# A change to a kernel

A Trainium2 kernel in raw Bass for eight cores. Each change is traced through the code before it is run; then its result is given, and at the end why.

## The inputs

From the reference program:

~~~python
D_MODEL = 2048
BATCH = 2
SEQ = 4096
DEPTH = 2
DEC_BATCH = 16
DEC_SEQ = 16
PAST_LEN = 2048
CHUNK = 64
N_MIXERS = 2
N_CONV_LAYERS = (DEPTH + 1) // 2
N_ATTN_LAYERS = DEPTH // 2
CONV_WIDTH = 31
CONV_STATE = CONV_WIDTH - 1
HEAD_DIM = 64
N_HEADS = D_MODEL // HEAD_DIM
N_KV_HEADS = N_HEADS // 8
GROUP = N_HEADS // N_KV_HEADS
QKV_DIM = (N_HEADS + 2 * N_KV_HEADS) * HEAD_DIM
WINDOW = 128
WIN_CHUNKS = WINDOW // CHUNK
BAND = WINDOW + CHUNK
N_BUCKETS = 32
MAX_DISTANCE = 128
D_FF = -(-8 * D_MODEL // (3 * 256)) * 256
EPS = 1e-6
kernel_name = "streaming_conformer_swa_sink_hybrid_step"
def setup_inputs(seed: int = 0) -> dict:
    key = jax.random.key(seed)
    ks = jax.random.split(key, 32)
    def nrm(k, shape, scale):
        return jax.random.normal(k, shape, jnp.float32) * scale
    D = D_MODEL
    return {
        "x_prompt": nrm(ks[0], (BATCH, SEQ, D), 1.0),
        "x_sample": nrm(ks[1], (DEC_BATCH, DEC_SEQ, D), 1.0),
        "c_prompt": nrm(ks[2], (BATCH, D), 1.0),
        "c_sample": nrm(ks[3], (DEC_BATCH, D), 1.0),
        "state_conv": nrm(ks[4], (N_CONV_LAYERS, DEC_BATCH, CONV_STATE, D), 0.5),
        "cache_win_k": nrm(ks[5], (N_ATTN_LAYERS, DEC_BATCH, WINDOW, N_KV_HEADS, HEAD_DIM), 1.0),
        "cache_win_v": nrm(ks[6], (N_ATTN_LAYERS, DEC_BATCH, WINDOW, N_KV_HEADS, HEAD_DIM), 1.0),
        "w_mod": nrm(ks[7], (DEPTH, D, 6 * D), 0.5 * D ** -0.5),
        "b_mod": nrm(ks[8], (DEPTH, 6 * D), 0.02),
        "norm_mix": 1.0 + nrm(ks[9], (DEPTH, D), 0.02),
        "norm_ffn": 1.0 + nrm(ks[10], (DEPTH, D), 0.02),
        "w_pw1": nrm(ks[11], (N_CONV_LAYERS, D, 2 * D), D ** -0.5),
        "b_pw1": nrm(ks[12], (N_CONV_LAYERS, 2 * D), 0.02),
        "w_dw": nrm(ks[13], (N_CONV_LAYERS, CONV_WIDTH, D), CONV_WIDTH ** -0.5),
        "b_dw": nrm(ks[14], (N_CONV_LAYERS, D), 0.02),
        "conv_ln_g": 1.0 + nrm(ks[15], (N_CONV_LAYERS, D), 0.02),
        "conv_ln_b": nrm(ks[16], (N_CONV_LAYERS, D), 0.02),
        "w_pw2": nrm(ks[17], (N_CONV_LAYERS, D, D), D ** -0.5),
        "b_pw2": nrm(ks[18], (N_CONV_LAYERS, D), 0.02),
        "w_qkv": nrm(ks[19], (N_ATTN_LAYERS, D, QKV_DIM), D ** -0.5),
        "b_qkv": nrm(ks[20], (N_ATTN_LAYERS, QKV_DIM), 0.02),
        "w_o": nrm(ks[21], (N_ATTN_LAYERS, N_HEADS * HEAD_DIM, D), (N_HEADS * HEAD_DIM) ** -0.5),
        "b_o": nrm(ks[22], (N_ATTN_LAYERS, D), 0.02),
        "attn_sinks": nrm(ks[23], (N_ATTN_LAYERS, N_HEADS), 1.0),
        "rel_bias_table": nrm(ks[24], (N_HEADS, N_BUCKETS), 0.5),
        "w_gu": nrm(ks[25], (DEPTH, D, 2 * D_FF), D ** -0.5),
        "w_down": nrm(ks[26], (DEPTH, D_FF, D), D_FF ** -0.5),
        "norm_out": 1.0 + nrm(ks[27], (D,), 0.02),
    }
~~~

## The kernel

This version passes the check below. Parts that the changes do not touch are left out, as marked.

~~~python
import numpy as np
# ... lines 2 to 8 stand in the diff
AF = mybir.ActivationFunctionType
ALU = mybir.AluOpType
D = 2048
KC = 16
DFF = 5632
NFF = 44
SEQ = 4096
NCORES = 8
# ... lines 17 to 23 stand in the diff
VO = {}
_o = 0
for _n, _c in [("bmod", 192), ("nmix", 32), ("nffn", 32), ("bpa", 16), ("bpg", 16), ("bdw", 16), ("lng", 16),
               ("lnb", 16), ("bpw2", 16), ("bq", 16), ("bkd", 4), ("bo", 16), ("nout", 16)]:
    VO[_n] = _o
    _o += _c
NVEC = _o
def t5_bucket_np(rel):
    nb = 16
    max_exact = 8
    ret = np.where(rel > 0, nb, 0)
    n = np.abs(rel)
    nf = np.maximum(n, 1).astype(np.float32)
# ... lines 37 to 45 stand in the diff
        self.sem = es.enter_context(nc.semaphore(name))
        self.n = 0
        self.last = None
        self.marked = True
        self.seen = {}
    def emit(self, inst):
        self.last = inst
        self.marked = False
        return inst
    def tick(self):
        if not self.marked:
            self.n += 1
            self.last.then_inc(self.sem, 1)
            self.marked = True
        return (self.sem, self.n)
    def wait(self, *ts):
        for t in ts:
            if t is None:
                continue
            sem, v = t
            if v <= 0:
                continue
            k = id(sem)
            if self.seen.get(k, 0) >= v:
                continue
# ... lines 71 to 77 stand in the diff
    cT = dt_in("cT", (128, KC, 3))
    flag_d = dt_in("flag", (128, 1))
    stT = dt_in("stT", (2, D, 30))
    ckT = dt_in("ckT", (2, 4, 128, 128))
# ... lines 82 to 93 stand in the diff
    wqkv = dt_in("wqkv", (10, 128, KC, 256))
    wo = dt_in("wo", (8, 128, KC, 256))
    wgu = dt_in("wgu", (88, 128, KC, 256))
    wdn = dt_in("wdn", (96, 128, GRP, 256))
    yT = dt_out("yT", (D, NQ))
    ucT = dt_out("ucT", (D, 62))
    cs_head = dt_out("cs_head", (2, D, 14))
    kp_o = dt_out("kp_o", (128, 256))
    vp_o = dt_out("vp_o", (128, 256))
# ... lines 103 to 121 stand in the diff
        CTs = sb("CTs", (128, KC, 3), F32)
        SCT = sb("SCT", (128, KC, 3), BF16)
        UFs = sb("UFs", (128, 2, 62), F32)
        ESK = sb("ESK", (1, 2, 32), BF16)
# ... lines 126 to 129 left out
        EPSC = sb("EPSC", (128, 1), F32)
        PS = [es.enter_context(nc.psum_tensor(f"ps{i}", [128, 512], F32)) for i in range(8)]
        def carve(raw, off, shape, dtype):
            n = int(np.prod(shape[1:]))
            bs = 2 if dtype == BF16 else 4
            v = raw[:, off:off + n * bs].bitcast(dtype)
            if len(shape) == 3:
                v = v.rearrange("p (a b) -> p a b", b=shape[2])
            elif len(shape) == 4:
# ... lines 139 to 145 stand in the diff
        BKVB = carve(UBraw, 33792 + 2048, (128, 512), F32)
        XP = carve(SCR, 0, (128, KC, 32), F32)
        RSTD = carve(SCR, 2048, (128, NH), F32)
        T1 = carve(SCR, 6912, (128, NH), F32)
        T1B = carve(SCR, 16640, (128, NH), F32)
        SQ = carve(SCR, 11776, (128, 2, NH), BF16)
        SG = carve(SCR, 16640, (128, 2, 512), F32)
        TMPE = carve(SCR, 20736, (128, 512), F32)
# ... lines 154 to 167 stand in the diff
        RDEN = carve(HBraw, 28672, (128, 2, 256), F32)
        OHS = carve(HBraw, 30720, (128, 255), F32)
        TBT = carve(HBraw, 31744, (128, 32), F32)
        PE = Eng(nc, nc.tensor, "s_pe", es)
        ACT = Eng(nc, nc.scalar, "s_act", es)
        DVE = Eng(nc, nc.vector, "s_dve", es)
        SP = Eng(nc, nc.sync, "s_sp", es)
        POOL = Eng(nc, nc.gpsimd, "s_pool", es)
        ld_sem = es.enter_context(nc.semaphore("ld"))
        ld2_sem = es.enter_context(nc.semaphore("ld2"))
        st_sem = es.enter_context(nc.semaphore("st"))
# ... lines 179 to 185 stand in the diff
            cnt[id(sem)] = cnt.get(id(sem), 0) + 1
            return (sem, 16 * cnt[id(sem)])
        def mm(out, lhsT, rhs, start, stop, **kw):
            return PE.emit(nc.tensor.matmul(out, lhsT=lhsT, rhs=rhs, start=start, stop=stop, **kw))
        def act(out, in_, func, **kw):
            return ACT.emit(nc.scalar.activation(out=out, in_=in_, func=func, **kw))
        def barrier():
            ts = [PE.tick(), ACT.tick(), DVE.tick()]
# ... lines 194 to 208 stand in the diff
        for b in range(16):
            wblock(f"mod0_{b}", wmod, b, KC)
# ... lines 211 to 220 stand in the diff
                wblock("kv_v", wqkv, 9, KC)
                for b in range(8):
                    wblock(f"q_{b}", wqkv, b, KC)
                for b in range(8):
                    wblock(f"wo_{b}", wo, b, KC)
            ngrp = (NFF + GRP - 1) // GRP
            for G in range(ngrp):
                j0, j1 = G * GRP, min(NFF, (G + 1) * GRP)
                for j in range(j0, j1):
                    wblock(f"gu{li}_{j}", wgu, 44 * li + j, KC)
                    if li == 0:
                        wblock(f"mod1_{j}", wmod, 48 + j, KC)
                        if j == NFF - 1:
                            for b in range(NFF, 48):
# ... lines 235 to 259 stand in the diff
        dma(SP, XP, xv[:, :, 0:32], ld_sem)
# ... lines 261 to 267 stand in the diff
            dma(SP, cs_head[b], stT[b, :, 16:30], st_sem)
        for b in range(2):
            dma(SP, ks_o[b, 0:112, :], ck[b, 16:128, :], st_sem)
            dma(SP, vs_o[b, 0:112, :], cv[b, 16:128, :], st_sem)
        DVE.wait(t_ld)
        ACT.wait(t_ld)
# ... lines 274 to 310 stand in the diff
            for (a, b_, bi) in [(0, 1152, 0), (1152, 1168, 1), (1168, 1184, 2)]:
                a2, b2 = max(lo, a + off if False else a), min(hi, b_)
                if a2 < b2:
                    out.append((a2, b2, bi))
            return out
        def rms_modulate(li, which, with_pre, part="all", banks=None):
# ... lines 317 to 319 left out
            tiles = [(c0, 512), (512, 1024), (1024, NH)]
            banks = banks or [PS[5], PS[6], PS[7]]
            for c in (range(KC) if part != "apply" else []):
# ... lines 323 to 328 left out
                PE.wait(ta)
# ... lines 330 to 332 left out
            if part != "apply":
                tp = PE.tick()
                ACT.wait(tp)
# ... lines 336 to 338 left out
                DVE.wait(ta)
# ... lines 340 to 347 left out
            DVE.wait(td)
            ACT.wait(td)
            tprev = [None, None]
            for c in range(KC):
# ... lines 352 to 357 left out
                ACT.wait(td)
                for (a, b_, bi) in SEGH:
                    a2 = max(a, c0)
                    act(HB[:, c, a2:b_], Tc[:, a2:b_], AF.Identity, scale=AM[:, c, bi:bi + 1],
                        bias=MOD[:, li, sh0 + c, bi:bi + 1])
                tprev[c % 2] = ACT.tick()
        rms_modulate.sq_free = [None, None]
        def resid_epilogue(bank, ncols, n, xlo, gsrc, bvec):
            ACT.wait(resid_epilogue.tfree)
            for (a, b_, bi) in segs(xlo, xlo + ncols):
                if bvec is None:
                    act(TMPE[:, a - xlo:b_ - xlo], bank[:, a - xlo:b_ - xlo], AF.Identity, scale=gsrc[:, n, bi:bi + 1])
                else:
                    act(TMPE[:, a - xlo:b_ - xlo], bank[:, a - xlo:b_ - xlo], AF.Identity,
                        scale=gsrc[:, n, bi:bi + 1], bias=bvec[:, n, bi:bi + 1])
            ta = ACT.tick()
            DVE.wait(ta)
            DVE.emit(nc.vector.tensor_tensor(out=X[:, n, xlo:xlo + ncols], in0=X[:, n, xlo:xlo + ncols],
                                             in1=TMPE[:, 0:ncols], op=ALU.add))
# ... lines 377 to 388 stand in the diff
                slot, bi = ring_use(f"{wname}_{b}")
                for h in range(2):
                    n = 2 * b + h
                    for (xlo, ncols) in tiles:
                        bank = PS[kk % 2]
                        PE.wait(bfree[kk % 2])
                        for k in range(KC):
                            mm(bank[:, 0:ncols], slot[:, k, 128 * h:128 * h + 128], rhs_of(k, xlo, ncols), k == 0, k == KC - 1)
                        tp = PE.tick()
                        ACT.wait(tp)
                        resid_epilogue(bank, ncols, n, xlo, MOD[:, li, gch:gch + 16, :], G1B)
                        bfree[kk % 2] = ACT.tick()
                        kk += 1
                ring_release(bi)
        def ffn(li, xlo_all, tiles):
# ... lines 404 to 411 left out
            for G in range(ngrp):
# ... lines 413 to 442 left out
                for b in range(8):
                    slot, bi = ring_use(f"dn{li}_{G}_{b}")
                    for h in range(2):
                        n = 2 * b + h
                        for (xlo, ncols) in tiles:
                            bank = PS[6 + dk % 2]
# ... lines 449 to 452 left out
                            tp = PE.tick()
                            ACT.wait(tp)
                            resid_epilogue(bank, ncols, n, xlo, MOD[:, li, gch:gch + 16, :], None)
                            dfree[dk % 2] = ACT.tick()
                            dk += 1
                    ring_release(bi)
        rms_modulate(0, 0, True, part="stats", banks=[PS[1], PS[2], PS[3]])
# ... lines 460 to 479 stand in the diff
                ba, bgt = PS[kk % 2], PS[2 + kk % 2]
                PE.wait(afree[kk % 2], gfree[kk % 2])
                for k in range(KC):
                    mm(ba[:, 0:ncols], slot[:, k, 0:128], HB[:, k, a:b_], k == 0, k == KC - 1)
                tpa = PE.tick()
                for k in range(KC):
# ... lines 486 to 641 stand in the diff
            dma(POOL, KT[:, :, 1152 + 144 * b:1152 + 144 * b + 128], ckT[b].rearrange("g p k -> p g k"), ld2_sem)
            t_c = dma(POOL, VTM[:, 18 + 2 * b, :], cv[b], ld2_sem)
        SP.wait(*tb)
        t_b = dma(SP, BKVB[:, :], bkv_d.partition_broadcast(128), ld_sem)
        tilesK = [(0, 512), (512, 512), (1024, 160)]
        slot, bi = ring_use("kv_k")
        kfree = [None, None]
        kk = 0
        def ktcol(xlo):
            return xlo if xlo < 1152 else (1280 if xlo < 1168 else 1424)
        for g in range(4):
            for (xlo, ncols) in tilesK:
                bank = PS[kk % 2]
# ... lines 655 to 660 left out
                ACT.wait(tp)
# ... lines 662 to 673 left out
        def tm_out(slot_, which, items):
            nonlocal so
            for (hcol, rows, dst) in items:
# ... lines 677 to 681 left out
                DVE.wait(tp, kv_t[so % 2])
# ... lines 683 to 686 left out
                SP.wait(td)
                kv_t[so % 2] = dma(SP, dst, KVST[0:rows, so % 2, :], kvst_sem[so % 2])
# ... lines 689 to 693 left out
        slot, bi = ring_use("kv_v")
        vfree = [None, None]
        vchunks = [(32 + 64 * i, 128 if i < 17 else 64, i) for i in range(18)] + [(32 + 1152, 16, 19), (32 + 1168, 16, 21)]
        for vi, (hcol, rows, vs) in enumerate(vchunks):
# ... lines 698 to 701 left out
            tp = PE.tick()
            DVE.wait(tp)
            DVE.emit(nc.vector.tensor_tensor(out=VTM[0:rows, vs, :], in0=bank[0:rows, 0:256], in1=BKVB[0:rows, 256:512],
                                             op=ALU.add))
            if vs < 2:
                mr = 128 if vs == 0 else 64
                tq = DVE.tick()
                DVE.wait(tq)
                DVE.emit(nc.vector.tensor_scalar_mul(out=VTM[0:mr, vs, :], in0=VTM[0:mr, vs, :], scalar1=FLAG[0:mr, 0:1]))
            vfree[vi % 2] = DVE.tick()
        tm_out(slot, 1, [(32 + 1024, 64, vp_o[0:64, :]), (32 + 1088, 64, vp_o[64:128, :]),
# ... lines 713 to 719 stand in the diff
        for b in range(8):
            slot, bi = ring_use(f"q_{b}")
            for h in range(2):
                n = 2 * b + h
                for (xlo, ncols) in tilesQ:
                    bank = PS[kk % 2]
# ... lines 726 to 729 left out
                    tp = PE.tick()
                    ACT.wait(tp)
                    act(QT[:, n, xlo - 128:xlo - 128 + ncols], bank[:, 0:ncols], AF.Identity,
                        bias=VTs[:, VO["bq"] + n:VO["bq"] + n + 1])
                    qfree[kk % 2] = ACT.tick()
# ... lines 735 to 741 stand in the diff
        t3 = dma(SP, ES64[:, :], sinks_d.partition_broadcast(128), ld_sem)
        ACT.wait(t3)
        act(ES64[:, :], ES64[:, :], AF.Exp)
        ta = ACT.tick()
        DVE.wait(ta)
# ... lines 747 to 754 left out
        barrier()
        for kt, (j0, nj) in enumerate([(0, 128), (128, 64)]):
# ... lines 757 to 760 left out
            DVE.wait(tp)
# ... lines 762 to 768 left out
            PE.wait(td)
        barrier()
# ... lines 771 to 776 left out
        for g in range(4):
            DVE.wait(PE.tick())
            for par in range(2):
                for b3 in range(3):
                    DVE.emit(nc.vector.tensor_copy(
                        out=PT[64:65, 3 * par + b3, 256:512].rearrange("o (a q) -> o a q", q=64),
# ... lines 783 to 789 stand in the diff
                qcol, nq, keys, par = its[i]
                b3 = (gi + i) % 3
                pp = slice(64 * par, 64 * par + 64)
                bS = PS[b3]
                PE.wait(sfree[b3])
                for kt, (kcol, vs, nk, msk) in enumerate(keys):
                    mm(bS[0:nk, 256 * kt:256 * kt + 4 * nq], KT[pp, g, kcol:kcol + nk], QT[pp, 4 * g:4 * g + 4, qcol:qcol + nq],
                       True, True, tile_position=(64 * par, 0))
# ... lines 798 to 812 left out
            def S_exp(i):
# ... lines 814 to 816 left out
                ACT.wait(st[("b", i)], ptfree.get(pb))
# ... lines 818 to 844 left out
            def PV_ln(i):
# ... lines 846 to 850 left out
                if nq == 64:
                    ACT.wait(tp, ofree[b2])
                    act(RDEN[pp, b2, 0:4 * nq], bO[pp, 256:256 + 4 * nq], AF.Ln)
                else:
                    DVE.wait(tp, ofree[b2])
# ... lines 856 to 863 left out
                ACT.wait(ta)
# ... lines 865 to 882 left out
            for i in range(n_it):
# ... lines 884 to 887 left out
                    S_bias(i + 2)
                PV_ln(i)
                PV_mult(i)
                if nxt:
# ... lines 892 to 907 stand in the diff
        for c in range(KC):
            ACT.wait(sqf[c % 2])
            act(SQ[:, c % 2, 32:NH], X[:, c, :], AF.Square)
            ta = ACT.tick()
            PE.wait(ta)
# ... lines 913 to 915 left out
        tp = PE.tick()
        ACT.wait(tp)
        for ti, (a, n_) in enumerate(tilesF):
            act(RSTD[:, 32 + a:32 + a + n_], banks[ti][:, 0:n_], AF.Sqrt, bias=EPSC[:, 0:1], scale=1.0 / D)
        ta = ACT.tick()
        DVE.wait(ta)
        DVE.emit(nc.vector.reciprocal(out=RSTD[:, 160:NH], in_=RSTD[:, 160:NH]))
        td = DVE.tick()
        barrier()
        YS = carve(SCR, 11776, (128, 2, NQ), F32)
        y_t = [None, None]
        for c in range(KC):
# ... lines 928 to 932 left out
            SP.wait(td)
            y_t[c % 2] = dma(SP, yT[128 * c:128 * c + 128, :], YS[:, c % 2, :], yst_sem[c % 2])
        SP.wait(y_t[0], y_t[1], uf_t[0], uf_t[1], kv_t[0], kv_t[1], (st_sem, 16 * cnt[id(st_sem)]))
    return nc
_NC_CACHE = {}
def _host_inputs(inp):
# ... lines 939 to 946 left out
    b_qkv = f(inp["b_qkv"])[0]
    b_pw1 = f(inp["b_pw1"])[0]
    bkd = np.stack([np.concatenate([b_qkv[2048 + 64 * g:2048 + 64 * g + 64]] * 2) for g in range(4)])
    rows = [f(inp["b_mod"]).reshape(192, 128), f(inp["norm_mix"]).reshape(32, 128), f(inp["norm_ffn"]).reshape(32, 128),
            b_pw1[:D].reshape(16, 128), b_pw1[D:].reshape(16, 128), f(inp["b_dw"]).reshape(16, 128),
            f(inp["conv_ln_g"]).reshape(16, 128), f(inp["conv_ln_b"]).reshape(16, 128), f(inp["b_pw2"]).reshape(16, 128),
            b_qkv[:2048].reshape(16, 128), bkd, f(inp["b_o"]).reshape(16, 128), f(inp["norm_out"]).reshape(16, 128)]
# ... lines 954 to 960 stand in the diff
    ohrel[bk, np.arange(255)] = 1.0
    def tile_w(W, nl):
        N = W.shape[1]
        return np.ascontiguousarray(W.reshape(nl, KC, 128, N // 256, 256).transpose(0, 3, 2, 1, 4).reshape(nl * (N // 256), 128, KC, 256))
    w_dn = f(inp["w_down"])
    wdn_t = np.zeros((2, 6, 8, 128, GRP, 256), np.float32)
    for li in range(2):
        for G in range(6):
            j0, j1 = G * GRP, min(NFF, (G + 1) * GRP)
            blk = w_dn[li, j0 * 128:j1 * 128, :].reshape(j1 - j0, 128, 8, 256)
# ... lines 971 to 979 stand in the diff
    }
    maps = []
    for i in range(NCORES):
# ... lines 983 to 985 left out
        lo = t0 - 160
# ... lines 987 to 997 left out
        kk = ckc[2 * i:2 * i + 2]
# ... lines 999 to 1039 left out
~~~

## The check

Each version is built for the chip and then run in the instruction-level simulator with its race detector on. The run must end, and the outputs must be finite and agree with the reference within bounds. A version can fail by a data race, a semaphore race, a deadlock, NaN or inf, wrong values, a read of memory that it has not written, or a refusal by the build. The simulator fills memory that was never written with NaN and refuses most reads of bytes that still belong to an earlier tile.

## Change 1, to the kernel above

~~~diff
--- before.py
+++ after.py
@@ -2,7 +2,7 @@
 import concourse.bass as bass
 import concourse.mybir as mybir
 from concourse.bass_utils import run_bass_kernel_spmd
-from contextlib import ExitStack, suppress
+from contextlib import ExitStack
 F32 = mybir.dt.float32
 BF16 = mybir.dt.bfloat16
 U8 = mybir.dt.uint8
@@ -17,7 +17,8 @@
 EPS = 1e-6
 NX = 1184
 NH = 1216
-NU = 1276
+NU = 1280
+NS = 4
 NQ = 1056
 NKT = 1440
 GRP = 8
@@ -37,9 +38,6 @@
     large = max_exact + (np.log(nf / max_exact) / np.float32(np.log(128 / max_exact)) * (nb - max_exact)).astype(np.int32)
     large = np.minimum(large, nb - 1)
     return ret + np.where(n < max_exact, n, large)
-STOP = None
-class _StopBuild(Exception):
-    pass
 class Eng:
     def __init__(self, nc, eng, name, es):
         self.e = eng
@@ -71,7 +69,7 @@
             self.e.wait_ge(sem, v)
             self.seen[k] = v
 def build_nc():
-    nc = bass.Bass("TRN2", target_bir_lowering=False)
+    nc = bass.Bass("TRN2", target_bir_lowering=False, dynamic_dma_scratch_size=8192)
     dt_in = lambda n, s: nc.dram_tensor(n, list(s), F32, kind="ExternalInput").ap()
     dt_out = lambda n, s: nc.dram_tensor(n, list(s), F32, kind="ExternalOutput").ap()
     xT = dt_in("xT", (D, NH))
@@ -82,12 +80,12 @@
     ck = dt_in("ck", (2, 128, 256))
     cv = dt_in("cv", (2, 128, 256))
     vecsT = dt_in("vecsT", (128, NVEC))
-    wdwT = dt_in("wdwT", (128, 31 * 16))
+    wdwP = dt_in("wdwP", (128, 512))
     bkv_d = dt_in("bkv", (1, 512))
     ohrel = dt_in("ohrel", (32, 255))
     tableT = dt_in("tableT", (32, 32))
     sinks_d = dt_in("sinks", (1, 32))
-    identf = dt_in("identf", (128, 128))
+    m4_d = dt_in("m4", (128, 32))
     wmod = dt_in("wmod", (96, 128, KC, 256))
     wpw1 = dt_in("wpw1", (16, 128, KC, 256))
     wpw2 = dt_in("wpw2", (8, 128, KC, 256))
@@ -103,19 +101,20 @@
     ks_o = dt_out("ks_o", (2, 128, 256))
     vs_o = dt_out("vs_o", (2, 128, 256))
     es = ExitStack()
-    with es, suppress(_StopBuild):
+    with es:
         sb = lambda n, s, d: es.enter_context(nc.sbuf_tensor(n, list(s), d))
         X = sb("X", (128, KC, NX), F32)
         HBraw = sb("HBraw", (128, KC * NH * 2), U8)
-        UBraw = sb("UBraw", (128, KC * NU * 2), U8)
-        RING = sb("RING", (128, 3, KC, 256), BF16)
+        UBraw = sb("UBraw", (128, KC * NX * 2), U8)
+        RING = sb("RING", (128, NS, KC, 256), BF16)
         SCR = sb("SCR", (128, 23808), U8)
         VTs = sb("VTs", (128, NVEC), F32)
         MOD = sb("MOD", (128, 2, 96, 3), F32)
         AM = sb("AM", (128, KC, 3), F32)
         G1B = sb("G1B", (128, KC, 3), F32)
-        IDB = sb("IDB", (128, 128), BF16)
-        IDF = sb("IDF", (128, 128), F32)
+        M4F = sb("M4F", (128, 32), F32)
+        M4 = sb("M4", (128, 32), BF16)
+        ONESF = sb("ONESF", (128, 128), F32)
         ONESB = sb("ONESB", (128, 128), BF16)
         FLAG = sb("FLAG", (128, 1), F32)
         FLAGB = sb("FLAGB", (128, 64), BF16)
@@ -139,7 +138,10 @@
                 v = v.rearrange("p (a b c) -> p a b c", b=shape[2], c=shape[3])
             return v
         HB = carve(HBraw, 0, (128, KC, NH), BF16)
-        UB = carve(UBraw, 0, (128, KC, NU), BF16)
+        U = carve(UBraw, 0, (128, 2, NU), BF16)
+        U4 = carve(UBraw, 5120, (128, 2, 4, NU), BF16)
+        STB = carve(UBraw, 25600, (128, KC, 60), BF16)
+        ZS = carve(UBraw, 0, (128, KC, NX), BF16)
         QT = carve(UBraw, 0, (128, KC, NQ), BF16)
         ACTR = carve(UBraw, 0, (128, 16, NX), BF16)
         KVST = carve(UBraw, 33792, (128, 2, 256), F32)
@@ -154,14 +156,14 @@
         KT = carve(SCR, 0, (128, 4, NKT), BF16)
         VTM = carve(SCR, 11520, (128, 22, 256), BF16)
         YST = carve(SCR, 0, (128, 2, NQ), F32)
-        Z = carve(HBraw, 0, (128, KC, 416), F32)
-        ZB = carve(HBraw, 26624, (128, 2, 416), BF16)
-        ZSQ = carve(HBraw, 28288, (128, 2, 416), BF16)
-        MEAN = carve(SCR, 0, (128, 416), F32)
-        MSQ = carve(SCR, 1664, (128, 416), F32)
-        RSC = carve(SCR, 3328, (128, 416), F32)
-        WDW = carve(SCR, 4992, (128, 31, 16), F32)
-        DG = carve(SCR, 7168, (128, 2, 31, 128), BF16)
+        Z = X
+        ACCZ = carve(SCR, 0, (128, NX), F32)
+        ACC2 = carve(SCR, 4736, (128, NX), F32)
+        SQT = carve(SCR, 9472, (128, 2, 416), F32)
+        TMP2 = carve(SCR, 9472, (128, 2, 512), F32)
+        DG = carve(SCR, 13568, (128, 2, 32, 32), BF16)
+        SGC = carve(SCR, 17664, (128, 2, 512), F32)
+        WP = carve(SCR, 21760, (128, 512), F32)
         BIAS = carve(HBraw, 0, (128, 4, 2, 512), F32)
         PT = carve(HBraw, 16384, (128, 6, 512), BF16)
         SS = carve(HBraw, 22528, (128, 3, 512), F32)
@@ -179,7 +181,8 @@
         kvst_sem = [es.enter_context(nc.semaphore(f"kvst{i}")) for i in range(2)]
         uf_sem = [es.enter_context(nc.semaphore(f"uf{i}")) for i in range(2)]
         yst_sem = [es.enter_context(nc.semaphore(f"yst{i}")) for i in range(2)]
-        slot_sem = [es.enter_context(nc.semaphore(f"slot{i}")) for i in range(3)]
+        slot_sem = [es.enter_context(nc.semaphore(f"slot{i}")) for i in range(NS)]
+        xr_sem = [[es.enter_context(nc.semaphore(f"xr{t}_{q}")) for q in range(4)] for t in range(3)]
         cnt = {}
         def dma(engw, out, in_, sem):
             engw.e.dma_start(out=out, in_=in_).then_inc(sem, 16)
@@ -194,15 +197,6 @@
             for e in (PE, ACT, DVE):
                 e.wait(*ts)
             return ts
-        def checkpoint(stage):
-            if STOP == stage:
-                barrier()
-                SP.wait(PE.tick(), ACT.tick(), DVE.tick())
-                POOL.wait(PE.tick())
-                for sem in [st_sem, ld_sem, ld2_sem] + uf_sem + kvst_sem + yst_sem + slot_sem:
-                    if cnt.get(id(sem)):
-                        SP.wait((sem, 16 * cnt[id(sem)]))
-                raise _StopBuild()
         plan = []
         def wblock(name, Wt, blk, nk):
             plan.append((name, nk, 256, Wt[blk, :, 0:nk, :]))
@@ -211,10 +205,14 @@
         for c in range(16):
             wblock(f"pw1_{c}", wpw1, c, KC)
             wblock(f"mod0_{16 + c}", wmod, 16 + c, KC)
-        for b in range(32, 48):
-            wblock(f"mod0_{b}", wmod, b, KC)
+            if c % 2 == 1:
+                wblock(f"mod0_{32 + c // 2}", wmod, 32 + c // 2, KC)
         for b in range(8):
             wblock(f"pw2_{b}", wpw2, b, KC)
+            if b >= 3:
+                wblock(f"mod0_{37 + b}", wmod, 37 + b, KC)
+        for b in range(45, 48):
+            wblock(f"mod0_{b}", wmod, b, KC)
         for li in range(2):
             if li == 1:
                 wblock("kv_k", wqkv, 8, KC)
@@ -235,25 +233,22 @@
                                 wblock(f"mod1_{b}", wmod, 48 + b, KC)
                 for b in range(8):
                     wblock(f"dn{li}_{G}_{b}", wdn, (li * 6 + G) * 8 + b, j1 - j0)
-        ring = {"next_pf": 0, "next_use": 0, "free": [None, None, None], "load": {}, "hold": None}
-        def ring_prefetch(i):
-            name, nk, ncols, src = plan[i]
-            s = i % 3
-            POOL.wait(ring["free"][s])
-            if ring["hold"] is not None and name == "kv_k":
-                POOL.wait(*ring["hold"])
-            ring["load"][i] = dma(POOL, RING[:, s, 0:nk, 0:ncols], src, slot_sem[s])
+        ring = {"use": 0, "load": {}}
+        def ring_prefetch(i, after=None):
+            if i < len(plan):
+                name, nk, ncols, src = plan[i]
+                POOL.wait(after)
+                ring["load"][i] = dma(POOL, RING[:, i % NS, 0:nk, 0:ncols], src, slot_sem[i % NS])
         def ring_use(name):
-            i = ring["next_use"]
+            i = ring["use"]
             assert plan[i][0] == name, (plan[i][0], name)
-            while ring["next_pf"] <= min(i + 2, len(plan) - 1):
-                ring_prefetch(ring["next_pf"])
-                ring["next_pf"] += 1
             PE.wait(ring["load"][i])
-            ring["next_use"] += 1
-            return RING[:, i % 3], i
+            ring["use"] += 1
+            return RING[:, i % NS], i
         def ring_release(i):
-            ring["free"][i % 3] = PE.tick()
+            ring_prefetch(i + NS, PE.tick())
+        for i in range(NS):
+            ring_prefetch(i)
         xv = xT.rearrange("(c p) t -> p c t", p=128)
         for q in range(4):
             dma(SP, X[:, 4 * q:4 * q + 4, :], xv[:, 4 * q:4 * q + 4, 32:NH], ld_sem)
@@ -261,7 +256,8 @@
         dma(SP, CTs[:], cT, ld_sem)
         dma(SP, FLAG[:], flag_d, ld_sem)
         dma(SP, VTs[:], vecsT, ld_sem)
-        dma(SP, IDF[:], identf, ld_sem)
+        dma(SP, M4F[:], m4_d, ld_sem)
+        dma(SP, WP, wdwP, ld_sem)
         t_ld = (ld_sem, 16 * cnt[id(ld_sem)])
         stv = stT.rearrange("b (c p) w -> b p c w", p=128)
         for b in range(2):
@@ -274,37 +270,31 @@
         DVE.emit(nc.vector.memset(ONESB[:], 1.0))
         DVE.emit(nc.vector.memset(ONE1[:], 1.0))
         DVE.emit(nc.vector.memset(EPSC[:], EPS))
-        DVE.emit(nc.vector.tensor_copy(out=IDB[:], in_=IDF[:]))
+        DVE.emit(nc.vector.memset(ONESF[:], 1.0))
+        DVE.emit(nc.vector.tensor_copy(out=M4[:], in_=M4F[:]))
         DVE.emit(nc.vector.tensor_copy(out=FLAGB[:], in_=FLAG[:, 0:1].to_broadcast([128, 64])))
         DVE.emit(nc.vector.memset(FLAGH[64:128, :], 1.0))
         DVE.emit(nc.vector.tensor_copy(out=FLAGH[0:64, :], in_=FLAG[0:64, 0:1].to_broadcast([64, 64])))
         act(SCT[:], CTs[:], AF.Silu)
         barrier()
-        checkpoint(0)
-        def mod_block(li, b, pbase=4, defer=False):
+        def mod_block(li, b, pbase=4, nb=2):
             slot, bi = ring_use(f"mod{li}_{b}")
-            bank = PS[pbase + (mod_block.k % 2)]
-            PE.wait(mod_block.free[mod_block.k % 2])
+            bk = pbase + mod_k[0] % nb
+            bank = PS[bk]
+            PE.wait(mod_free[bk])
             for h in range(2):
                 for k in range(KC):
                     mm(bank[:, 4 * h:4 * h + 3], slot[:, k, 128 * h:128 * h + 128], SCT[:, k, :], k == 0, k == KC - 1)
             ring_release(bi)
-            tp = PE.tick()
-            kslot = mod_block.k % 2
-            mod_block.k += 1
-            def evac():
-                DVE.wait(tp)
-                for h in range(2):
-                    n = 2 * b + h
-                    DVE.emit(nc.vector.tensor_scalar_add(out=MOD[:, li, n, :], in0=bank[:, 4 * h:4 * h + 3],
-                                                         scalar1=VTs[:, VO["bmod"] + 96 * li + n:VO["bmod"] + 96 * li + n + 1]))
-                mod_block.free[kslot] = DVE.tick()
-            if defer:
-                return evac
-            evac()
-            return None
-        mod_block.k = 0
-        mod_block.free = [None, None]
+            mod_k[0] += 1
+            DVE.wait(PE.tick())
+            for h in range(2):
+                n = 2 * b + h
+                DVE.emit(nc.vector.tensor_scalar_add(out=MOD[:, li, n, :], in0=bank[:, 4 * h:4 * h + 3],
+                                                     scalar1=VTs[:, VO["bmod"] + 96 * li + n:VO["bmod"] + 96 * li + n + 1]))
+            mod_free[bk] = DVE.tick()
+        mod_k = [0]
+        mod_free = [None] * 8
         SEGH = [(0, 1184, 0), (1184, 1200, 1), (1200, 1216, 2)]
         def segs(lo, hi, off=0):
             out = []
@@ -377,12 +367,13 @@
             resid_epilogue.tfree = DVE.tick()
             return resid_epilogue.tfree
         resid_epilogue.tfree = None
-        def proj_resid(wname, rhs_of, tiles, gch, bname, li):
+        def set_gb(bname, li, gch):
             for n in range(KC):
                 DVE.emit(nc.vector.tensor_scalar_mul(out=G1B[:, n, :], in0=MOD[:, li, gch + n, :],
                                                      scalar1=VTs[:, VO[bname] + n:VO[bname] + n + 1]))
-            tg = DVE.tick()
-            ACT.wait(tg)
+            ACT.wait(DVE.tick())
+        def proj_resid(wname, rhs_of, tiles, gch, bname, li):
+            set_gb(bname, li, gch)
             bfree = [None, None]
             kk = 0
             for b in range(8):
@@ -460,20 +451,29 @@
         for b in range(16):
             mod_block(0, b)
         barrier()
-        checkpoint(1)
         rms_modulate(0, 0, True, part="apply")
         barrier()
-        checkpoint(2)
         t_st = None
         for b in range(2):
-            t_st = dma(POOL, UB[:, :, 1184 + 46 * b:1184 + 46 * b + 30], stv[b], ld2_sem)
+            t_st = dma(POOL, STB[:, :, 30 * b:30 * b + 30], stv[b], ld2_sem)
+        DVE.wait(t_st)
+        DVE.emit(nc.vector.memset(U[:, :, 1276:NU], 0.0))
         tiles1 = [(0, 512), (512, 1024), (1024, NH)]
+        ctiles = [(0, 384), (384, 384), (768, 416)]
+        UL = NU - 24
         afree = [None, None]
         gfree = [None, None]
         sgfree = [None, None]
         uf_t = [None, None]
+        cfree = [None, None, None]
+        sqfree = [None, None]
+        u4_t = {}
+        conv_t = {}
+        ncv = 0
         kk = 0
-        for c in range(KC):
+        def pw1_chunk(c):
+            nonlocal kk
+            cb = c % 2
             slot, bi = ring_use(f"pw1_{c}")
             for (a, b_) in tiles1:
                 ncols = b_ - a
@@ -486,156 +486,195 @@
                     mm(bgt[:, 0:ncols], slot[:, k, 128:256], HB[:, k, a:b_], k == 0, k == KC - 1)
                 tpg = PE.tick()
                 ACT.wait(tpg, sgfree[kk % 2])
-                act(SG[:, kk % 2, 0:ncols], bgt[:, 0:ncols], AF.Sigmoid, bias=VTs[:, VO["bpg"] + c:VO["bpg"] + c + 1])
+                act(SGC[:, kk % 2, 0:ncols], bgt[:, 0:ncols], AF.Sigmoid, bias=VTs[:, VO["bpg"] + c:VO["bpg"] + c + 1])
                 gfree[kk % 2] = ACT.tick()
                 DVE.wait(gfree[kk % 2], tpa)
                 ba_s = VTs[:, VO["bpa"] + c:VO["bpa"] + c + 1]
                 def glu(out, lo, hi):
                     DVE.emit(nc.vector.scalar_tensor_tensor(out=out, in0=ba[:, lo:hi], scalar=ba_s,
-                                                            in1=SG[:, kk % 2, lo:hi], op0=ALU.add, op1=ALU.mult))
+                                                            in1=SGC[:, kk % 2, lo:hi], op0=ALU.add, op1=ALU.mult))
                 if a < 1024:
-                    glu(UB[:, c, a:b_], 0, ncols)
+                    glu(U[:, cb, a:b_], 0, ncols)
                 else:
-                    glu(UB[:, c, 1024:1184], 0, 160)
-                    glu(UB[:, c, 1214:1230], 160, 176)
-                    glu(UB[:, c, 1260:1276], 176, 192)
-                    DVE.wait(uf_t[c % 2])
-                    glu(UFs[:, c % 2, 0:30], 130, 160)
-                    glu(UFs[:, c % 2, 30:62], 160, 192)
-                    tu = DVE.tick()
-                    SP.wait(tu)
-                    uf_t[c % 2] = dma(SP, ucT[128 * c:128 * c + 128, :], UFs[:, c % 2, :], uf_sem[c % 2])
+                    glu(U[:, cb, 1024:1184], 0, 160)
+                    glu(U[:, cb, 1214:1230], 160, 176)
+                    glu(U[:, cb, 1260:1276], 176, 192)
+                    DVE.wait(uf_t[cb])
+                    glu(UFs[:, cb, 0:30], 130, 160)
+                    glu(UFs[:, cb, 30:62], 160, 192)
                 afree[kk % 2] = DVE.tick()
                 sgfree[kk % 2] = afree[kk % 2]
                 if a == 0:
                     DVE.wait(afree[kk % 2])
-                    DVE.emit(nc.vector.tensor_scalar_mul(out=UB[:, c, 0:160], in0=UB[:, c, 0:160], scalar1=FLAG[:, 0:1]))
+                    DVE.emit(nc.vector.tensor_scalar_mul(out=U[:, cb, 0:160], in0=U[:, cb, 0:160], scalar1=FLAG[:, 0:1]))
                 kk += 1
+            SP.wait(afree[(kk - 1) % 2])
+            uf_t[cb] = dma(SP, ucT[128 * c:128 * c + 128, :], UFs[:, cb, :], uf_sem[cb])
             ring_release(bi)
-            mod_block(0, 16 + c)
-        DVE.wait(t_st)
-        barrier()
-        checkpoint(3)
-        SP.wait(PE.tick(), ACT.tick(), DVE.tick())
-        tw = dma(SP, WDW, wdwT.rearrange("p (w c) -> p w c", c=16), ld_sem)
-        DVE.wait(tw)
-        ACT.wait(tw)
-        ctiles = [(0, 384), (384, 384), (768, 416)]
-        units = [(zlo, zn, c) for (zlo, zn) in ctiles for c in range(KC)]
-        dgfree = [None, None]
-        cfree = [None, None, None, None]
-        zdone = [None] * KC
-        zbfree = [None, None]
-        conv_t = {}
-        st_read = [None]
-        NDV = 26
-        def emit_conv(u):
-            zlo, zn, c = units[u]
-            b = u % 2
-            samp = zn > 384
-            DVE.wait(dgfree[b])
-            ACT.wait(dgfree[b])
-            DVE.emit(nc.vector.tensor_tensor(out=DG[:, b, 0:NDV, :], in0=IDB[:].unsqueeze(1).to_broadcast([128, NDV, 128]),
-                                             in1=WDW[:, 0:NDV, c:c + 1].to_broadcast([128, NDV, 128]), op=ALU.mult))
-            td = DVE.tick()
-            for w in range(NDV, 31):
-                act(DG[:, b, w, :], IDB[:], AF.Identity, scale=WDW[:, w, c:c + 1])
-            ta = ACT.tick()
-            bank = PS[u % 4]
-            PE.wait(td, ta, cfree[u % 4])
-            for w in range(31):
-                mm(bank[:, 0:384], DG[:, b, w, :], UB[:, c, zlo + 2 + w:zlo + 2 + w + 384], w == 0, w == 30)
-            if samp:
-                for w in range(31):
-                    mm(bank[:, 384:416], DG[:, b, w, :],
-                       UB[:, c, 1184:1276].rearrange("p (b t) -> p b t", t=46)[:, :, w:w + 16], w == 0, w == 30)
-            conv_t[u] = PE.tick()
-            dgfree[b] = conv_t[u]
-        def emit_post(u):
-            zlo, zn, c = units[u]
-            b = u % 2
-            bank = PS[u % 4]
-            bdw = VTs[:, VO["bdw"] + c:VO["bdw"] + c + 1]
-            ACT.wait(conv_t[u], zdone[c])
-            act(Z[:, c, 0:zn], bank[:, 0:zn], AF.Identity, bias=bdw)
-            tz = ACT.tick()
-            cfree[u % 4] = tz
-            DVE.wait(tz, zbfree[b])
-            DVE.emit(nc.vector.tensor_copy(out=ZB[:, b, 0:zn], in_=Z[:, c, 0:zn]))
-            td = DVE.tick()
-            ACT.wait(tz, zbfree[b])
-            act(ZSQ[:, b, 0:zn], Z[:, c, 0:zn], AF.Square)
-            ta = ACT.tick()
-            PE.wait(td, ta)
-            if c == 0:
-                PE.wait(st_read[0])
-            mm(PS[4][:, 0:zn], ONESB[:], ZB[:, b, 0:zn], c == 0, c == KC - 1)
-            mm(PS[5][:, 0:zn], ONESB[:], ZSQ[:, b, 0:zn], c == 0, c == KC - 1)
-            zbfree[b] = PE.tick()
-            if c != KC - 1:
-                return
-            ts = zbfree[b]
-            DVE.wait(ts)
-            DVE.emit(nc.vector.tensor_scalar_mul(out=MEAN[:, 0:zn], in0=PS[4][:, 0:zn], scalar1=1.0 / D))
-            t1_ = DVE.tick()
-            DVE.wait(t1_)
-            DVE.emit(nc.vector.tensor_tensor(out=MSQ[:, 0:zn], in0=MEAN[:, 0:zn], in1=MEAN[:, 0:zn], op=ALU.mult))
-            t2_ = DVE.tick()
-            DVE.wait(t2_)
-            DVE.emit(nc.vector.scalar_tensor_tensor(out=RSC[:, 0:zn], in0=PS[5][:, 0:zn], scalar=1.0 / D, in1=MSQ[:, 0:zn],
+        def shift_chunk(c):
+            cb = c % 2
+            DVE.emit(nc.vector.tensor_copy(out=U[:, cb, 1184:1276].rearrange("p (b t) -> p b t", t=46)[:, :, 0:30],
+                                           in_=STB[:, c, :].rearrange("p (b t) -> p b t", t=30)))
+            DVE.wait(DVE.tick(), conv_t.get((c - 2, 2)))
+            for j in range(4):
+                for s in range(4):
+                    DVE.emit(nc.vector.tensor_copy(out=U4[32 * s:32 * s + 32, cb, j, 0:UL],
+                                                   in_=U[32 * j:32 * j + 32, cb, 8 * s:8 * s + UL]))
+            DVE.emit(nc.vector.tensor_tensor(out=DG[:, cb, :, :], in0=M4[:].unsqueeze(1).to_broadcast([128, 32, 32]),
+                                             in1=WP[:, 32 * c:32 * c + 32].unsqueeze(2).to_broadcast([128, 32, 32]),
+                                             op=ALU.mult))
+            u4_t[c] = DVE.tick()
+        def conv_chunk(c):
+            nonlocal ncv
+            cb = c % 2
+            PE.wait(u4_t[c])
+            for t, (zlo, zn) in enumerate(ctiles):
+                bank = PS[4 + t]
+                PE.wait(cfree[t])
+                for q in range(8):
+                    for j in range(4):
+                        mm(bank[32 * j:32 * j + 32, 0:384], DG[:, cb, 8 * j + q, :], U4[:, cb, j, zlo + 2 + q:zlo + 386 + q],
+                           q == 0, q == 7, tile_position=(0, 32 * j))
+                if zn > 384:
+                    for q in range(8):
+                        for j in range(4):
+                            mm(bank[32 * j:32 * j + 32, 384:416], DG[:, cb, 8 * j + q, :],
+                               U4[:, cb, j, 1184:1276].rearrange("p (b t) -> p b t", t=46)[:, :, q:q + 16],
+                               q == 0, q == 7, tile_position=(0, 32 * j))
+                conv_t[c, t] = PE.tick()
+                bdw = VTs[:, VO["bdw"] + c:VO["bdw"] + c + 1]
+                ACT.wait(conv_t[c, t], sqfree[ncv % 2])
+                act(Z[:, c, zlo:zlo + zn], bank[:, 0:zn], AF.Identity, bias=bdw)
+                act(SQT[:, ncv % 2, 0:zn], bank[:, 0:zn], AF.Square, bias=bdw)
+                cfree[t] = ACT.tick()
+                DVE.wait(cfree[t])
+                if c == 0:
+                    DVE.emit(nc.vector.tensor_copy(out=ACCZ[:, zlo:zlo + zn], in_=Z[:, c, zlo:zlo + zn]))
+                    DVE.emit(nc.vector.tensor_copy(out=ACC2[:, zlo:zlo + zn], in_=SQT[:, ncv % 2, 0:zn]))
+                else:
+                    DVE.emit(nc.vector.tensor_tensor(out=ACCZ[:, zlo:zlo + zn], in0=ACCZ[:, zlo:zlo + zn],
+                                                     in1=Z[:, c, zlo:zlo + zn], op=ALU.add))
+                    DVE.emit(nc.vector.tensor_tensor(out=ACC2[:, zlo:zlo + zn], in0=ACC2[:, zlo:zlo + zn],
+                                                     in1=SQT[:, ncv % 2, 0:zn], op=ALU.add))
+                sqfree[ncv % 2] = DVE.tick()
+                ncv += 1
+        for c in range(KC):
+            pw1_chunk(c)
+            mod_block(0, 16 + c, pbase=7, nb=1)
+            shift_chunk(c)
+            if c > 0:
+                conv_chunk(c - 1)
+            if c % 2 == 1:
+                mod_block(0, 32 + c // 2, pbase=7, nb=1)
+        conv_chunk(KC - 1)
+        t_acc = DVE.tick()
+        PE.wait(t_acc)
+        stfree = None
+        ap_t = {}
+        rs_t = [None] * 3
+        for t, (zlo, zn) in enumerate(ctiles):
+            PE.wait(stfree)
+            mm(PS[0][:, 0:zn], ONESF[:], ACCZ[:, zlo:zlo + zn], True, True)
+            mm(PS[1][:, 0:zn], ONESF[:], ACC2[:, zlo:zlo + zn], True, True)
+            tp = PE.tick()
+            mean, rs, msq = ACCZ[:, zlo:zlo + zn], ACC2[:, zlo:zlo + zn], SQT[:, t % 2, 0:zn]
+            DVE.wait(tp)
+            DVE.emit(nc.vector.tensor_scalar_mul(out=mean, in0=PS[0][:, 0:zn], scalar1=1.0 / D))
+            DVE.wait(DVE.tick())
+            DVE.emit(nc.vector.tensor_tensor(out=msq, in0=mean, in1=mean, op=ALU.mult))
+            DVE.wait(DVE.tick())
+            DVE.emit(nc.vector.scalar_tensor_tensor(out=rs, in0=PS[1][:, 0:zn], scalar=1.0 / D, in1=msq,
                                                     op0=ALU.mult, op1=ALU.subtract))
-            t3_ = DVE.tick()
-            st_read[0] = t3_
-            ACT.wait(t3_)
-            act(RSC[:, 0:zn], RSC[:, 0:zn], AF.Sqrt, bias=EPSC[:, 0:1], scale=1.0)
-            t4_ = ACT.tick()
-            DVE.wait(t4_)
-            DVE.emit(nc.vector.reciprocal(out=RSC[:, 0:zn], in_=RSC[:, 0:zn]))
-            t5_ = DVE.tick()
-            DVE.wait(t5_)
-            for cc in range(KC):
-                DVE.emit(nc.vector.tensor_tensor(out=Z[:, cc, 0:zn], in0=Z[:, cc, 0:zn], in1=MEAN[:, 0:zn], op=ALU.subtract))
-                tq = DVE.tick()
-                DVE.wait(tq)
-                DVE.emit(nc.vector.tensor_tensor(out=Z[:, cc, 0:zn], in0=Z[:, cc, 0:zn], in1=RSC[:, 0:zn], op=ALU.mult))
-                tq = DVE.tick()
-                ACT.wait(tq)
-                act(UB[:, cc, zlo:zlo + zn], Z[:, cc, 0:zn], AF.Silu, scale=VTs[:, VO["lng"] + cc:VO["lng"] + cc + 1],
-                    bias=VTs[:, VO["lnb"] + cc:VO["lnb"] + cc + 1])
-                zdone[cc] = ACT.tick()
-        emit_conv(0)
-        nmod = 32
-        pending = None
-        for u in range(len(units)):
-            if u + 1 < len(units):
-                emit_conv(u + 1)
-            if pending is not None:
-                pending()
-                pending = None
-            emit_post(u)
-            if u % 2 == 1 and nmod < 48:
-                pending = mod_block(0, nmod, pbase=6, defer=True)
-                nmod += 1
-        if pending is not None:
-            pending()
-        while nmod < 48:
-            mod_block(0, nmod, pbase=6)
-            nmod += 1
-        barrier()
-        checkpoint(4)
+            stfree = DVE.tick()
+            ACT.wait(stfree)
+            act(rs, rs, AF.Ln, bias=EPSC[:, 0:1])
+            ACT.wait(ACT.tick())
+            act(rs, rs, AF.Exp, scale=-0.5)
+            rs_t[t] = ACT.tick()
+        set_gb("bpw2", 0, 32)
+        xr_t = {}
+        def ln_apply(t, c):
+            zlo, zn = ctiles[t]
+            z = Z[:, c, zlo:zlo + zn]
+            DVE.wait(rs_t[t])
+            DVE.emit(nc.vector.tensor_tensor(out=z, in0=z, in1=ACCZ[:, zlo:zlo + zn], op=ALU.subtract))
+            DVE.wait(DVE.tick())
+            DVE.emit(nc.vector.tensor_tensor(out=z, in0=z, in1=ACC2[:, zlo:zlo + zn], op=ALU.mult))
+            ACT.wait(DVE.tick())
+            act(ZS[:, c, zlo:zlo + zn], z, AF.Silu, scale=VTs[:, VO["lng"] + c:VO["lng"] + c + 1],
+                bias=VTs[:, VO["lnb"] + c:VO["lnb"] + c + 1])
+            ap_t[t, c] = ACT.tick()
+            SP.wait(ap_t[t, c])
+            xr_t[t, c // 4] = dma(SP, X[:, c, zlo:zlo + zn], xv[:, c, 32 + zlo:32 + zlo + zn], xr_sem[t][c // 4])
+        pbank = [None] * 8
+        pk = [2]
+        xep = [None, None]
+        ek = [0]
+        def pw2_epilogue(t, n, bk, tp):
+            zlo, zn = ctiles[t]
+            e = ek[0] % 2
+            ek[0] += 1
+            ACT.wait(tp, xep[e])
+            for (a, b_, bi) in segs(zlo, zlo + zn):
+                act(TMP2[:, e, a - zlo:b_ - zlo], PS[bk][:, a - zlo:b_ - zlo], AF.Identity,
+                    scale=MOD[:, 0, 32 + n, bi:bi + 1], bias=G1B[:, n, bi:bi + 1])
+            pbank[bk] = ACT.tick()
+            DVE.wait(pbank[bk], xr_t[t, n // 4])
+            DVE.emit(nc.vector.tensor_tensor(out=X[:, n, zlo:zlo + zn], in0=X[:, n, zlo:zlo + zn],
+                                             in1=TMP2[:, e, 0:zn], op=ALU.add))
+            xep[e] = DVE.tick()
+        blocks = [ring_use(f"pw2_{b}") for b in range(3)]
+        done = []
+        for t, (zlo, zn) in enumerate(ctiles):
+            now = []
+            for n in range(6):
+                now.append(pk[0] % 8)
+                pk[0] += 1
+            for c in range(KC):
+                ln_apply(t, c)
+                if c < len(done):
+                    pw2_epilogue(*done[c])
+            for c in range(KC):
+                PE.wait(ap_t[t, c])
+                for n in range(6):
+                    if c == 0:
+                        PE.wait(pbank[now[n]])
+                    mm(PS[now[n]][:, 0:zn], blocks[n // 2][0][:, c, 128 * (n % 2):128 * (n % 2) + 128],
+                       ZS[:, c, zlo:zlo + zn], c == 0, c == KC - 1)
+                    if c == KC - 1:
+                        now[n] = (t, n, now[n], PE.tick())
+            done = now
+        for slot, bi in blocks:
+            ring_release(bi)
+        for args in done:
+            pw2_epilogue(*args)
+        for b in range(3, 8):
+            slot, bi = ring_use(f"pw2_{b}")
+            for n in (2 * b, 2 * b + 1):
+                for t, (zlo, zn) in enumerate(ctiles):
+                    bk = pk[0] % 8
+                    if bk == 7:
+                        pk[0] += 1
+                        bk = 0
+                    pk[0] += 1
+                    PE.wait(pbank[bk])
+                    for k in range(KC):
+                        mm(PS[bk][:, 0:zn], slot[:, k, 128 * (n % 2):128 * (n % 2) + 128], ZS[:, k, zlo:zlo + zn],
+                           k == 0, k == KC - 1)
+                    pw2_epilogue(t, n, bk, PE.tick())
+            ring_release(bi)
+            PE.wait(pbank[7])
+            mod_block(0, 37 + b, pbase=7, nb=1)
+        for b in range(45, 48):
+            mod_block(0, b, pbase=7, nb=1)
+        barrier()
         tilesX = [(0, 512), (512, 512), (1024, 160)]
-        proj_resid("pw2", lambda k, xlo, n_: UB[:, k, xlo:xlo + n_], tilesX, 32, "bpw2", 0)
-        barrier()
-        checkpoint(5)
         rms_modulate(0, 1, False)
         barrier()
         ffn(0, 0, tilesX)
         barrier()
-        checkpoint(6)
         rms_modulate(1, 0, False)
         tb = barrier()
-        checkpoint(7)
-        ring["hold"] = tb
         POOL.wait(*tb)
         t_c = None
         for b in range(2):
@@ -713,7 +752,6 @@
                          (32 + 1152, 16, vs_o[0, 112:128, :]), (32 + 1168, 16, vs_o[1, 112:128, :])])
         ring_release(bi)
         barrier()
-        checkpoint(8)
         tilesQ = [(128, 352), (480, 352), (832, 352)]
         qfree = [None, None]
         kk = 0
@@ -735,7 +773,6 @@
                     kk += 1
             ring_release(bi)
         barrier()
-        checkpoint(9)
         SP.wait(PE.tick(), ACT.tick(), DVE.tick())
         t1 = dma(SP, OHS[0:32, :], ohrel, ld_sem)
         t2 = dma(SP, TBT[0:32, :], tableT, ld_sem)
@@ -783,7 +820,6 @@
                         in_=ES64[64:65, 8 * g + par:8 * g + 8:2].unsqueeze(2).to_broadcast([1, 4, 64])))
             tsk = DVE.tick()
             PE.wait(tsk)
-            checkpoint(50)
             its = [(qcol, nq, keys, par) for (qcol, nq, keys) in qblocks for par in range(2)]
             st = {}
             def S_mm(i):
@@ -892,16 +928,13 @@
                     S_exp(i + 2)
             gi += n_it
         barrier()
-        checkpoint(10)
         proj_resid("wo", lambda k, xlo, n_: QT[:, k, xlo - 128:xlo - 128 + n_], tilesQ, 32, "bo", 1)
         barrier()
-        checkpoint(11)
         rms_modulate(1, 1, False)
         barrier()
         DVE.wait(kv_t[0], kv_t[1])
         ffn(1, 128, tilesQ)
         barrier()
-        checkpoint(12)
         tilesF = [(128, 512), (640, 512), (1152, 32)]
         banks = [PS[5], PS[6], PS[7]]
         sqf = [None, None]
@@ -954,7 +987,9 @@
     vecs = np.concatenate(rows, axis=0)
     assert vecs.shape[0] == NVEC
     vecsT = np.ascontiguousarray(vecs.T)
-    wdwT = np.ascontiguousarray(f(inp["w_dw"])[0].reshape(31, 16, 128).transpose(2, 0, 1).reshape(128, 31 * 16))
+    wd = np.zeros((32, D), np.float32)
+    wd[:31] = f(inp["w_dw"])[0]
+    wdwP = np.ascontiguousarray(wd.reshape(4, 8, 16, 4, 32).transpose(0, 4, 2, 3, 1).reshape(128, 512))
     rel = np.arange(255) - 191
     bk = t5_bucket_np(rel)
     ohrel = np.zeros((32, 255), np.float32)
@@ -971,9 +1006,9 @@
             wdn_t[li, G, :, :, 0:j1 - j0, :] = blk.transpose(2, 1, 0, 3)
     wdn_t = wdn_t.reshape(96, 128, GRP, 256)
     shared = {
-        "vecsT": vecsT, "wdwT": wdwT, "bkv": np.ascontiguousarray(b_qkv[2048:].reshape(1, 512)), "ohrel": ohrel,
+        "vecsT": vecsT, "wdwP": wdwP, "bkv": np.ascontiguousarray(b_qkv[2048:].reshape(1, 512)), "ohrel": ohrel,
         "tableT": np.ascontiguousarray(f(inp["rel_bias_table"]).T), "sinks": f(inp["attn_sinks"]).reshape(1, 32),
-        "identf": np.eye(128, dtype=np.float32),
+        "m4": np.tile(np.eye(32, dtype=np.float32), (4, 1)),
         "wmod": tile_w(f(inp["w_mod"]).reshape(2 * D, 6 * D), 2),
         "wpw1": tile_w(wpw1, 1), "wpw2": tile_w(f(inp["w_pw2"])[0], 1), "wqkv": tile_w(f(inp["w_qkv"])[0], 1),
         "wo": tile_w(f(inp["w_o"])[0], 1), "wgu": tile_w(wgu.reshape(2 * D, 2 * DFF), 2), "wdn": wdn_t,
~~~

### Trace

1. Diff in order.
   - `suppress`, `STOP` and `checkpoint` go. NU becomes 1280, NS=4, DMA scratch becomes 8192.
   - `wdwT`/`identf` give way to `wdwP`/`m4`.
   - UBraw shrinks. RING has 4 slots. M4F, M4 and ONESF replace IDB and IDF.
   - New carves are U, U4, STB, ZS, ACCZ, ACC2, SQT, TMP2, DG, SGC and WP. `Z = X`.
   - Semaphores: `slot_sem`×4, `xr_sem` 3×4.
   - Plan order, ring and mod_block are rewritten.
   - pw1 interleaves with a column-tiled conv on PS4..6, with mod on PS7. LN statistics use fp32 matmuls on PS0/1.
   - X is reloaded by DMA. pw2 runs over rotating banks.
   - The `hold` wait goes. The host packs `wdwP` and `m4`.

2. Space.
   - UBraw: 40832 to 37888, −2944. RING: 24576 to 32768, +8192.
   - Constants: −768 (IDB 256, IDF 512), +704 (128+64+512). Net +5184 bytes.
   - The scratch argument reserves 8192 instead of the 16 KiB the Trainium skill (SBUF) gives, so 8192 bytes come back. Growth is covered.

3. Do the carves fit and stay apart?
   - UBraw: U ends at 5120, U4 at 5120+20480=25600, STB at 27520. ZS and ACTR end at 37888. BKVB ends at 35840+2048=37888, exactly the end.
   - SCR: ACCZ 4736, ACC2 9472, SQT 12800, TMP2 13568, DG 17664, SGC 21760, WP 23808. All fit.
   - WP is loaded at the start. rms_modulate then uses T1B at 16640..21504, below 21760, and TMPE (20736..22784) is first written after the conv. WP survives.

4. Ring.
   - Loads 0..3 are issued at the start; `ring_release(i)` issues i+4 after `PE.tick()`, into slot i%4.
   - pw1 plan: pw1_c, mod0_{16+c}, and on odd c mod0_{32+c//2}; the loop uses them in that order, ending with mod0_39.
   - Next come pw2_0..2, pw2_3, mod0_40, up to pw2_7, mod0_44, then 45..47. Uses match (37+3=40, 37+7=44).
   - Three blocks are held; pw2_3 was loaded by the release of mod0_39, so nothing starves.
   - Each slot semaphore has one DMA in flight. The removed `hold` guarded only a ring load, and KT still follows `POOL.wait(*tb)`.

5. U and U4 contents: is any column unwritten?
   - glu writes 0..1183, 1214..1229 and 1260..1275. The STB copy writes 1184..1213 and 1230..1259, and the memset writes 1276..1279.
   - UL=1256, so s=3 copies U 24..1279. All are written before `DVE.wait(DVE.tick(), conv_t.get((c - 2, 2)))`.
   - conv reads U4 up to 768+386+7=1161 exclusive. The sample view reaches 1184+46+7+15=1252, below 1256. The unwritten tail is not read.

6. Conv arithmetic.
   - Row group s holds U shifted by 8s; step q reads zlo+2+q, so the tap is 8s+q at U[zlo+2+8s+q], the old formula. Samples use 8s+q from 1184+46b, again the old one.
   - Tap 31 has weight zero and meets finite data.
   - Host: reshape (s,q,c,j,r), transposed to (s,r,c,j,q), gives column 32c+8j+q, which DG uses as index 8j+q. M4[p,i] is one where p%32==i, so partition 32j+i receives channel 32j+i.

7. PSUM in the conv.
   - `tile_position=(0, 32 * j)` matches the output start partition 32j, with K=128. Four groups are open at once in one bank; PSUM's page has a start clear bits per bank × written quadrant, so the four do not disturb each other.
   - The 384:416 group starts after 0:384 is complete; its clear leaves data alone. Column tiles may share a bank; all have one row tile.
   - ACT reads after conv_t; PE rewrites after `cfree[t]`.

8. Buffer reuse, c=0, 8, 15.
   - At c=0 `get` gives None. At c=8, U4 and DG buffer 0 wait for conv_t[6,2], set in iteration 7. conv(7) waits u4_t[7].
   - Iteration 15: shift(15), conv(14), mod0_39, then conv(15) with no shift between. Does conv(15) read ACCZ without waiting for conv(14)'s DVE write? The Trainium skill (VectorE) says a same-engine read-after-write needs a semaphore.
   - ncv is 45 at t=0. ACT waits sqfree[1], the tick of ncv 43, then DVE waits cfree[0]. Tick 43 covers ncv 42, which wrote tile 0. For t=1, sqfree[0] is 44, covering 43; for t=2, sqfree[1] is 45, covering 44. Closed through ACT.

9. `Z = X`: who still needs x? The barrier after the apply pass precedes all conv work. The residual needs x again: `SP.wait(ap_t[t, c])` follows the Silu that read z, then xv columns 32+zlo.. come back, matching the initial load's offset of 32. UFs are stored after the last tile's afree tick, and their rewrite waits uf_t.

10. LN.
   - `PE.wait(t_acc)` covers every ACCZ/ACC2 add and the DVE reads of PS0/1. Operands are fp32 on both sides, N at most 416.
   - mean overwrites ACCZ after tp. msq and rs each have a DVE self-wait. PE waits stfree before t=1. Ln(var+eps) then exp(−0.5·) is rsqrt, with an ACT self-wait between; sums are of fp32 squares, so variance stays positive for this data.
   - `ln_apply` waits rs_t, which transitively covers the mean.
   - ZS overwrites U4: ACT already waited conv_t[15,2], and DVE's U reads through `ACT.wait(DVE.tick())`.

11. pw2, held blocks.
   - Banks: t=0 uses 2..7, t=1 uses 0..5, t=2 uses 6,7,0..3. In t=0 pbank is None, but `PE.wait(ap_t[0,0])` covers ACT's reads and, through ACT, DVE's evacuation of PS7. In t=1, PS0/1 were read before stfree, known to ACT. The t=0 epilogues are emitted in the t=1 apply loop, before banks 2..5 are rewritten.
   - Six accumulations are open in six separate banks.

12. Reload semaphores: four DMAs share `xr_sem[t][q]`. The Trainium skill (DMA) warns that a partial count proves nothing. Epilogues for t run after all sixteen `ln_apply(t, ·)` have been emitted, so xr_t[t,n//4] is 64, the full total. No cycle: the reload needs ACT work emitted earlier.

13. Remaining pw2.
   - pk=20 gives bank 4, then 5, 6, and 7 skipped to 0. `PE.wait(pbank[7])` guards the mod bank; later uses wait mod_free[7].
   - TMP2 overlaps SQT, but ACT waited stfree for t=2, after msq was read. xep covers alternate TMP2 halves. Through n=15 every xr semaphore is waited by DVE, then the barrier.
   - `set_gb` reads MOD 32..47, blocks 16..23, long finished.

14. Smaller items: the STB load has 2048 runs, 128 per engine plus a completion, against 512 sixteen-byte entries if 8192 bytes per partition serve one engine. Whether left-out lines name IDB or IDF cannot be seen. The printed uses are all gone, as are those of UB.

15. Forecast: no fault follows from the printed lines. The riskiest new access is the reload into X while it holds z, closed by `SP.wait(ap_t[t, c])` and `DVE.wait(pbank[bk], xr_t[t, n // 4])`. The version should pass. The residual doubt is the builder's view of the smaller scratch and the cross-quadrant copies.

Verdict before the run: it passes the check (chance of passing: 82 in 100).

### Result

The version passed the check. It also gave the right result on a Trainium2 chip.

## Why change 1 passed

A near version failed with a data race:

~~~text
PsumBankConflict: PSUM bank conflict (core 0): Activation READ(ps3) and the earlier PE WRITE(ps3) both use PSUM bank 3, partitions 0-31, and nothing orders them: the earlier instruction is PE instruction #5018 and engine Activation is only synchronized with PE instructions through #5010.
Prior Instruction I-6908 :  PE Matmult out=[dt.float32@ps3_set:[[512, 128], [1, 384]]] in=[dt.bfloat16@UBraw_set+384:[[18944, 128], [1, 384]], dt.bfloat16@RING_set+4224:[[16384, 128], [1, 128]]] start_tensor_calc=True stop_tensor_calc=False tile_size=(128, 128) tile_position=(0, 0) 
[cut]
~~~

From that version to this one:

~~~diff
--- before.py
+++ after.py
@@ -635,4 +635,5 @@
                 if c < len(done):
                     pw2_epilogue(*done[c])
+            for c in range(KC):
                 PE.wait(ap_t[t, c])
                 for n in range(6):
~~~

The easiest place to break is the bank rotation in the held-block part of pw2. Tile 0 fills banks 2..7 and tile 1 takes 0..5, so banks 2..5 are rewritten while their tile 0 sums still await ACT. The guard `PE.wait(pbank[now[n]])` helps only if `pbank` already holds the tick of that epilogue.

The separate second `for c in range(KC):` ensures this. All six calls `pw2_epilogue(*done[c])` are emitted before the first matmul of the next tile.

In the near version that line is missing. At t=1, c=0, only the epilogue of bank 2 has been emitted when all six matmuls start. For bank 3 `pbank` is still None, so PE waits on nothing for that bank.

The message names this matmul. `UBraw_set+384` is `ZS` chunk 0 at zlo 384, and `RING_set+4224` is slot 1 plus 128 columns, hence n=3, bank 3. The ACT read is then likely the tile 0 epilogue of n=1; its wait covers only older PE work. The deciding rule comes from the code and the message: a tick must be recorded before the wait that looks it up.

The trace in hindsight. The forecast was right. Step 11 decided it: it runs the banks 2..7, 0..5, then 6, 7, 0..3 and places the tile 0 epilogues before banks 2..5 are rewritten, which is the order the near version lost. Step 12 does not rest on the two-loop order: the epilogues of a tile run in the next tile's iteration or after the loop, so in the near version too all sixteen reloads are emitted before the epilogues that wait for 64. Step 14 left open the smaller DMA scratch and any hidden use of the removed names, and step 15 the cross-quadrant copies. The build, the simulator run and the correct chip result settle these for this kernel.

To carry over. When PSUM banks rotate between tiles and the free ticks live in a Python table, check that the evacuation of each bank is emitted, and its tick stored, before the matmul that looks the tick up. Merging two loops over the same index can break this without removing any wait.
